# A change to a kernel

A Trainium2 kernel in raw Bass. Each change is traced through the code before it is run; then its result is given, and at the end why.

## The inputs

From the reference program:

~~~python
D_MODEL = 1024
BATCH = 1
SEQ = 512
DEPTH = 2
GRID_W = 64
CTX_LEN = 256
D_SSM = 512
D_FNET = 512
SSM_GROUP = 16
N_SSM_GROUPS = D_SSM // SSM_GROUP
STATE = 64
N_FNET_HEADS = 4
FNET_HEAD = D_FNET // N_FNET_HEADS
D_FF = 2816
N_MOD = 9
EPS = 1e-6
DT_MIN = 1e-3
DT_MAX = 1e-1
POS_BASE = 10000.0
kernel_name = "hybrid_s5_fnet_macaron_adaln_block"
_drawn_inputs = setup_inputs
def setup_inputs(seed: int = 0) -> dict:
    key = jax.random.key(seed)
    ks = jax.random.split(key, 24)
    f32 = jnp.float32
    D = D_MODEL
    G, P, H = N_SSM_GROUPS, STATE, SSM_GROUP
    nrm = lambda k, shape, s: jax.random.normal(k, shape, f32) * s
    n_idx = jnp.arange(P, dtype=f32)
    return {
        "x": nrm(ks[0], (BATCH, SEQ, D), 1.0),
        "c": nrm(ks[1], (BATCH, D), 1.0),
        "ctx": nrm(ks[2], (BATCH, CTX_LEN, D), 1.0),
        "c_ctx": nrm(ks[3], (D,), 1.0),
        "w_ada": nrm(ks[4], (DEPTH, D, N_MOD * D), 0.5 * D ** -0.5),
        "b_ada": nrm(ks[5], (DEPTH, N_MOD * D), 0.01),
        "norm_g": 1.0 + nrm(ks[6], (DEPTH, 6, D), 0.02),
        "ffn1_gu": nrm(ks[7], (DEPTH, D, 2 * D_FF), D ** -0.5),
        "ffn1_down": nrm(ks[8], (DEPTH, D_FF, D), D_FF ** -0.5),
        "ffn2_gu": nrm(ks[9], (DEPTH, D, 2 * D_FF), D ** -0.5),
        "ffn2_down": nrm(ks[10], (DEPTH, D_FF, D), D_FF ** -0.5),
        "w_in": nrm(ks[11], (DEPTH, D, D_SSM + D_FNET), D ** -0.5),
        "w_out": nrm(ks[12], (DEPTH, D_SSM + D_FNET, D), (D_SSM + D_FNET) ** -0.5),
        "ssm_lam_re": -0.5 + nrm(ks[13], (DEPTH, 2, G, P), 0.01),
        "ssm_lam_im": math.pi * n_idx + nrm(ks[14], (DEPTH, 2, G, P), 0.01),
        "ssm_log_dt": jax.random.uniform(ks[15], (DEPTH, 2, G), f32, math.log(DT_MIN), math.log(DT_MAX)),
        "ssm_b_re": nrm(ks[16], (DEPTH, 2, G, P, H), (2 * H) ** -0.5),
        "ssm_b_im": nrm(ks[17], (DEPTH, 2, G, P, H), (2 * H) ** -0.5),
        "ssm_c_re": nrm(ks[18], (DEPTH, 2, G, H, P), 2 ** -0.5),
        "ssm_c_im": nrm(ks[19], (DEPTH, 2, G, H, P), 2 ** -0.5),
        "ssm_d": nrm(ks[20], (DEPTH, D_SSM), 1.0),
        "w_glu": nrm(ks[21], (DEPTH, D_SSM, D_SSM), D_SSM ** -0.5),
        "w_fmix": nrm(ks[22], (DEPTH, N_FNET_HEADS, FNET_HEAD, FNET_HEAD), FNET_HEAD ** -0.5),
    }
def setup_inputs(seed=0):
    import zlib
    import numpy as np
    out = dict(_drawn_inputs(seed))
    spreads = {}
    factors = {'b_ada': 3.746, 'norm_g': 4.388, 'ssm_lam_re': 8.0}
    for name, (base, spread) in spreads.items():
        noise = np.random.default_rng([zlib.crc32(name.encode()), seed]).standard_normal(out[name].shape)
        drawn = base * np.exp(spread * noise) if base else spread * noise
        out[name] = __import__('jax').numpy.asarray(drawn.astype(out[name].dtype))
    for name, factor in factors.items():
        out[name] = (out[name] * factor).astype(out[name].dtype)
    return out
~~~

## The kernel

This version passes the check below. Parts that the changes do not touch are left out, as marked.

~~~python
import math
from contextlib import ExitStack
import numpy as np
import concourse.bass as bass
from concourse import mybir
DEPTH, D, SEQ, CTX = 2, 1024, 512, 256
TOK = SEQ + CTX
FF = 2816
KC = D // 128
FC = FF // 128
NMOD = 9
EPS = 1e-6
# ... lines 13 to 15 left out
GH = 16
# ... lines 17 to 37 left out
LAT, CTXV = 0, 1
def token_segments(tok0):
    return [(CTX, TOK, LAT)] if tok0 else [(0, CTX, CTXV), (CTX, TOK, LAT)]
def build(nc, x, c, ctx_in, c_ctx, w_ada, b_ada, norm_g, ffn1_gu, ffn1_down, ffn2_gu, ffn2_down, w_in, w_out,
# ... lines 42 to 46 left out
    def sb(name, shape, kb, dt=f32):
        return nc.alloc_sbuf_tensor_at(name, shape, dt, offset=BASE + int(kb * K))
    def sem(name):
        return stack.enter_context(nc.semaphore(name))
    def scratch(name, shape):
        return nc.dram_tensor(name, shape, f32, kind="Internal").ap()
    xT = sb("xT", [128, KC, TOK], 0)
    hH = sb("hH", [128, KC, TOK], 24, f32r)
    hL = sb("hL", [128, KC, TOK], 48, f32r)
# ... lines 56 to 67 left out
    ident = keep("ident", [128, 128])
    ones = keep("ones", [128, 8])
    siluC = keep("siluC", [128, KC, 2])
    skipD = keep("skipD", [128, 2, DEPTH, HC])
    coefA = keep("coefA", [128, KC, 2])
    coefS = keep("coefS", [128, KC, 2])
# ... lines 74 to 82 left out
    rstdX = keep("rstdX", [128, 8])
# ... lines 84 to 91 left out
    sq = sb("sq", [128, KC, TOK], 170)
    sgate = sb("sgate", [128, 2, TOK], 194)
    midF = sb("midF", [128, 2, TOK], 200)
    tmpN = sb("tmpN", [128, 2, TOK], 200)
# ... lines 96 to 102 stand in the diff
    ada_early += ada_early[0:2]
    prow = sb("prow", [128, 6, 128], 122)
    pdt = sb("pdt", [128, 4], 125)
    posR = sb("posR", [128, 4, SEQ // GRID_W], 125.25)
# ... lines 107 to 132 left out
    za, zb, zc, zd, zp = (sb(n, [128, QT, NCH], 150 + 3 * i) for i, n in enumerate(("za", "zb", "zc", "zd", "zp")))
# ... lines 134 to 141 left out
    Ws = [sb(f"Ws{q}", [128, 2, QT, 128], kb) for q, kb in enumerate((72, 88, 100, 138))]
    Tz = [sb(f"Tz{q}", [128, QG, 128], kb) for q, kb in enumerate((80, 96, 108, 134))]
# ... lines 144 to 147 left out
    ostage = sb("ostage", [128, 4, D], 24)
    ps = stack.enter_context(nc.psum_tensor("ps", [128, 8, 512], f32))
# ... lines 150 to 159 left out
    w_used = sem("w_used")
# ... lines 161 to 204 left out
    bc_y = sem("bc_y")
    y_norm = sem("y_norm")
    x_new = sem("x_new")
# ... lines 208 to 219 stand in the diff
    rows = sem("rows")
    fmix_in = sem("fmix_in")
    ct_ps = sem("ct_ps")
# ... lines 223 to 269 left out
    made = {"ffn": 0, "mix": 0, "post": 0, "pre": 0, "gen": 0, "spill": 0}
# ... lines 271 to 278 left out
    def make_ffn(tag, layer, gu, down, tok0, ride0, gen):
        nonlocal unit
        F = Section("ffn", FFN_COUNTS)
        F.tag, F.layer, F.tok0, F.ride0, F.base = tag, layer, tok0, ride0, unit
        unit += 6 * (FC // 2)
# ... lines 284 to 290 stand in the diff
        return F
    def make_norm(layer, k, tok0, weight, S=None):
        N = Section("post", {})
        N.spill = S.spill if S else None
        N.layer, N.k, N.tok0, N.weight = layer, k, tok0, weight
        return N
    def make_pre(layer, k, tok0):
        N = Section("pre", {})
        N.layer, N.k, N.tok0, N.sq = layer, k, tok0, sq
        N.banks = (4, 5) if k == 1 else (6, 7)
        return N
    def make_mixer(tag, layer, gen):
        nonlocal unit
        M = Section("mix", MIX_COUNTS)
        M.tag, M.layer, M.base = tag, layer, unit
        unit += 8 + 2 + 8
        M.late = [unit + 2]
        M.gen = gen
        M.spill = make_spill()
        M.tok0 = CTX if layer == DEPTH - 1 else 0
# ... lines 311 to 315 left out
    M0 = make_mixer("m0", 0, F1_0.gen)
    F2_0 = make_ffn("f20", 0, ffn2_gu, ffn2_down, 0, 28, False)
    F1_1 = make_ffn("f11", 1, ffn1_gu, ffn1_down, 0, None, True)
    M1 = make_mixer("m1", 1, F1_1.gen)
# ... lines 320 to 327 left out
    pres = [pre_first] + [p[3] for p in plan[:-1]]
    for p, pre, N in zip(plan, pres, [None] + [p[2] for p in plan]):
        p[1].pre = pre
        p[1].post = p[2]
        pre.after = N
# ... lines 333 to 338 left out
    def seg_ps(bank_ctx, bank_lat, vec):
        return ps[:, bank_lat, 0:SEQ] if vec == LAT else ps[:, bank_ctx, 0:CTX]
    def halves(tok0):
        return [(CTX, SEQ)] if tok0 else [(0, TOK // 2), (TOK // 2, TOK // 2)]
# ... lines 343 to 353 left out
    def split_hi(act, n):
# ... lines 355 to 357 left out
        if n >= SPLIT_SLOTS:
            act.wait_ge(w_used, n - SPLIT_SLOTS + 1)
        nc.scalar.activation(wH[:, n % SPLIT_SLOTS, :], raw[:, n % RAW_SLOTS, :], ACT.Copy).then_inc(w_hi, 1)
    def split_lo(dve, n):
# ... lines 362 to 364 left out
        nc.vector.tensor_tensor(wL[:, n % SPLIT_SLOTS, :], raw[:, n % RAW_SLOTS, :],
                                wH[:, n % SPLIT_SLOTS, :].bitcast(f32), ALU.subtract).then_inc(w_lo, 1)
    def three(pairs, dst, first, last):
        n = 0
        for wh, wl, xh, xl in pairs:
            for a, b in ((wh, xh), (wh, xl), (wl, xh)):
                ins = nc.tensor.matmul(dst, a, b, start=first and n == 0, stop=last and n == 3 * len(pairs) - 1)
                n += 1
        return ins
    def project(tok0, slot, wpairs, xh, xl, shift=0):
        for i, (t0, w) in enumerate(halves(tok0)):
            t0 -= shift
            ins = three([(a, b, xh[:, k, t0:t0 + w], xl[:, k, t0:t0 + w]) for k, (a, b) in enumerate(wpairs)],
                        ps[:, 2 * slot + i, 0:w], True, True)
        return ins
    def wtile(n, cols=128):
        s = n % SPLIT_SLOTS
# ... lines 382 to 396 stand in the diff
            load_unit(sp, F.base + i + 1, F.gu[:, :, FF + f * 128:FF + (f + 1) * 128])
        gate_up(0, 0)
        gate_up(1, 2)
        for s in range(NPH - 1):
            gate_up(2 * s + 2, 4 + 6 * s)
            gate_up(2 * s + 3, 6 + 6 * s)
            if s == 0 and F.gen:
# ... lines 404 to 408 left out
        if F.gen:
            sp.wait_ge(e_store, F.gen.n0["e_store"] + 16 * PIECES)
# ... lines 411 to 416 left out
    def ride_at(F, s, j):
        q = 2 * s + j - F.late_rides
        return F.ride0 + q if F.ride0 is not None and q >= 0 else None
    def last_ride(F, s):
        return F.ride0 + FFN_RIDES - 1 if F.ride0 is not None and F.late_rides and s == NPH - 2 else None
# ... lines 422 to 427 left out
    def ada_steps(dve, R, first, last):
        before = STEPS * (R - FIRST_RIDES)
        w = adaW[:, R % 2]
        stt, ts_ = nc.vector.scalar_tensor_tensor, nc.vector.tensor_scalar
        for i in range(first, last):
            k, v = i // 2, 1 - i % 2
            needed = before + (i if i < 4 else i - 1)
            if needed:
                dve.wait_ge(ada_step, needed)
            if i == 0:
                dve.wait_ge(ada_ready[R % 2], 16 * ((R - FIRST_RIDES) // 2 + 1))
                ins = ts_(adaP[:], w[:, 0], siluC[:, 0, 0:1], None, ALU.mult)
            elif i == 1:
                ins = ts_(w[:, 0], w[:, 0], siluC[:, 0, 1:2], None, ALU.mult)
            else:
                at = w[:, 1 - v]
                ins = stt(at, w[:, k], siluC[:, k, v:v + 1], adaP[:] if i == 3 else at, ALU.mult, ALU.add)
            ins.then_inc(ada_step, 1)
# ... lines 446 to 452 left out
    def ada_turn(pe, R, bank, col):
        pe.wait_ge(ada_rows, R + 1)
        nc.tensor.transpose(ps[:, bank, col:col + 128], modrow[:], ident[:]).then_inc(ada_turned, 1)
    def take_rows(act, R, bank, col):
# ... lines 457 to 461 left out
        for j in range(RIDE):
            ins = nc.scalar.activation(modrow[32 * j:32 * j + 2, :], ps[32 * j:32 * j + 2, bank, col:col + 128], ACT.Copy)
        ins.then_inc(ada_rows, 1)
    def take_turned(act, R, bank, col):
        act.wait_ge(ada_turned, R + 1)
        nc.scalar.activation(modraw[:, R * RIDE:(R + 1) * RIDE, :],
                             ps[:, bank, col:col + 32 * RIDE].rearrange("p (a b) -> p a b", b=32)[:, :, 0:2], ACT.Copy)\
            .then_inc(ada_taken, 1)
    def ada_columns(pe, R, bank, col):
        pe.wait_ge(ada_step, STEPS * (R - FIRST_RIDES + 1))
        for j in range(RIDE):
            for v in range(2):
                ins = nc.tensor.matmul(ps[:, bank, col + 2 * j + v:col + 2 * j + v + 1],
                                       adaW[:, R % 2, 1 - v, j * 128:(j + 1) * 128], ones[:, 0:1], start=True, stop=True)
        ins.then_inc(ada_used, 1)
    def take_columns(act, R, bank, col):
        act.wait_ge(ada_used, R + 1)
        nc.scalar.activation(modraw[:, R * RIDE:(R + 1) * RIDE, :],
                             ps[:, bank, col:col + 2 * RIDE].rearrange("p (a b) -> p a b", b=2), ACT.Copy)\
# ... lines 481 to 487 left out
    def wait_tile(pe, F, g):
        if g < 4:
            pair, part = 0, g
        elif (g - 4) % 12 < 4 and g < 4 + 12 * (NPH - 1):
            pair, part = (g - 4) // 12 + 1, (g - 4) % 12
# ... lines 493 to 497 left out
        if part % 2 == 0:
            pe.wait_ge(gate_read, F.n0["gate_read"] + 2 * pair + part // 2 + 1)
        else:
            pe.wait_ge(up_read, F.n0["up_read"] + 2 * pair + part // 2 + 1)
    def ffn_tensor(pe, F, pre):
        def gate_up(i, g, ride):
# ... lines 504 to 509 left out
            wh, wl = wtile(n)
            project(F.tok0, tile_slot(F, g), [(wh[:, k, :], wl[:, k, :]) for k in range(KC)], hH, hL).then_inc(w_used, 1)
        def down(i, g, p, between=None):
# ... lines 513 to 530 left out
            ins.then_inc(w_used, 2)
        def last_down():
# ... lines 533 to 535 left out
            def part(m, wh, wl, s, first, last):
# ... lines 537 to 546 left out
            for m in range(3):
                part(m, bh, bl, s0 + 1, False, True).then_inc(down_ready, 1)
            for m in range(3, KC - 2):
                wait_tile(pe, F, g + m - F.slots)
                part(m, ah, al, s0, True, False)
                part(m, bh, bl, s0 + 1, False, True).then_inc(down_ready, 1)
# ... lines 553 to 563 left out
            ins.then_inc(w_used, 2)
# ... lines 565 to 586 left out
    def ffn_scalar(act, F, N):
        def next_ride(R):
            if R < F.ride0 + FFN_RIDES:
                ada_dma(act, R)
        if F.ride0 is not None:
            act.wait_ge(h_lo, KC * F.pre.nth + KC)
            next_ride(F.ride0)
            next_ride(F.ride0 + 1)
        def gate(i, g, f, ride):
            act.wait_ge(w_used, F.base + i + 1)
            if ride is not None:
# ... lines 598 to 604 left out
        def up(i, f):
            act.wait_ge(up_read, F.n0["up_read"] + f + 1)
            nc.scalar.activation(midH[:, f % 4, F.tok0:TOK], midF[:, f % 2, F.tok0:TOK], ACT.Copy).then_inc(mid_hi, 1)
# ... lines 608 to 611 left out
        for s in range(NPH - 1):
# ... lines 613 to 616 left out
            piece = s - 1 if F.gen and 1 <= s <= PIECES else None
            if piece is not None:
                gen_take_turned(act, F.layer, F.gen, piece)
            split_hi(act, F.base + 8 + 6 * s + 3)
            split_hi(act, F.base + 9 + 6 * s + 3)
            if F.gen and s == 0:
                gen_take_columns(act, F.gen)
            if piece is not None:
                gen_take_lags(act, F.gen, piece)
# ... lines 626 to 629 left out
    def ffn_vector(dve, F):
        for m in range(KC):
            nc.vector.memset(yT[:, m, F.tok0:TOK], 0.0).then_inc(down_read, 1)
        def up(i, g, f):
            dve.wait_ge(w_used, F.base + i + 1)
# ... lines 635 to 642 left out
            nc.vector.tensor_tensor(midL[:, f % 4, F.tok0:TOK], midF[:, f % 2, F.tok0:TOK],
                                    midH[:, f % 4, F.tok0:TOK].bitcast(f32), ALU.subtract).then_inc(mid_lo, 1)
        def down(i, g, p, ride=None, last=None):
            for m in range(KC):
# ... lines 647 to 650 left out
                if ride is not None:
                    ada_steps(dve, ride, KC + m, KC + m + 1)
                if last is not None and m < 4:
                    ada_steps(dve, last, KC + 2 * m, KC + 2 * m + 2)
                if m < KC - 1:
                    dve.wait_ge(down_ready, F.n0["down_ready"] + 7 * p + m + 1)
                else:
                    dve.wait_ge(w_used, F.base + i + 2)
                if last is not None and m == LAST_RIDE_CHUNK:
                    take_columns_late(dve, last, 2 * tile_slot(F, g + m), TOK // 2)
                dve.wait_ge(down_read, F.n0["down_read"] + 8 * p + m + 1)
                nc.vector.tensor_tensor(sb_pair(yT[:, m, :], F.tok0), ps_pair(tile_slot(F, g + m), F.tok0),
                                        sb_pair(yT[:, m, :], F.tok0), ALU.add).then_inc(down_read, 1)
            if p < NPH - 1:
# ... lines 665 to 674 stand in the diff
                ada_steps(dve, ride_at(F, s, 1), 0, STEPS)
            for j in range(2):
                i, g, f = 4 + 6 * s + 2 * j, 4 + 12 * s + 2 * j, 2 + 2 * s + j
                if j and more:
                    ada_steps(dve, ride_at(F, s + 1, 0), 0, KC)
                elif j and last_ride(F, s) is not None:
                    ada_steps(dve, last_ride(F, s), 0, KC)
# ... lines 682 to 685 left out
        if F.tok0 == 0:
# ... lines 687 to 692 left out
            dve.wait_ge(w_used, F.base + 6 * NPH)
# ... lines 694 to 705 left out
    def gen_sync(sp, l, F):
        sp.wait_ge(x_spill, 16 * F.spill)
        sp.wait_ge(h_lo, KC * F.pre.nth + KC)
        for i, (bt, ct) in enumerate(((b_re, c_re), (b_im, c_im))):
            sp.dma_start(brow[:, i], bt[l].rearrange("d (q g) p h -> (g p) (d q) h", g=2)).then_inc(rows, 16)
            sp.dma_start(crow[:, i], ct[l].rearrange("d (q g) h p -> (g h) (d q) p", g=8)).then_inc(rows, 16)
    def gen_columns(pe, S):
        pe.wait_ge(rows, S.n0["rows"] + 16 * 4)
        idv = ident[:].rearrange("r (a g h) -> r g a h", a=QP, g=2)
# ... lines 715 to 720 left out
    def gen_take_columns(act, S):
        act.wait_ge(ct_ps, S.n0["ct_ps"] + 1)
        nc.scalar.activation(CTr[:].rearrange("p t h -> p (t h)"), ps[:, 6, :], ACT.Copy)
        nc.scalar.activation(CTi[:].rearrange("p t h -> p (t h)"), ps[:, 7, :], ACT.Copy, scale=-1.0).then_inc(ct, 1)
    def gen_turn(pe, S, i):
# ... lines 726 to 730 left out
        for a in range(2):
            for t in range(QP):
                ins = nc.tensor.transpose(ps[:, 6 + a, t * 128:(t + 1) * 128], gV[:, a, t, :], ident[:])
        ins.then_inc(vt_ps, 1)
    def gen_take_turned(act, l, S, i):
        act.wait_ge(vt_ps, S.n0["vt_ps"] + i + 1)
        nc.scalar.activation(gVT[:].rearrange("p a t c -> p a (t c)"), ps[:, 6:8, :], ACT.Copy).then_inc(vt, 1)
        act.wait_ge(vt, S.n0["vt"] + i + 1)
        act.dma_start(piece_of(VT_d, l, i, 128), gVT[:]).then_inc(vt_store, 16)
    def gen_lags(pe, S, i):
# ... lines 741 to 743 left out
        def lag_term(c0, c1, a, dd, rhs, first, last):
            for p in range(QP):
                for g2 in range(2):
                    half = slice(g2 * NST, (g2 + 1) * NST)
                    ins = nc.tensor.matmul(ps[32 * p:32 * p + 32, 6 + g2, c0:c1], Bw[half, a, dd, p, :], rhs(half, a, dd, p),
                                           start=first, stop=last)
# ... lines 750 to 767 left out
    def gen_take_lags(act, S, i):
# ... lines 769 to 773 left out
        nc.scalar.activation(strip[:, :, cols], ps[:, 6:8, cols], ACT.Copy).then_inc(strip_taken, 1)
    def spill_x(pool, S, pre):
        if pre.after:
            wait_x(pool, pre.after, POOL_CHUNKS[-1])
            wait_x(pool, pre.after, DVE_CHUNKS[-1])
# ... lines 779 to 781 left out
        pool.dma_start(x_d, xT[:].rearrange("p k t -> p (k t)")).then_inc(x_spill, 16)
        pool.wait_ge(x_spill, 16 * S.spill)
        pool.wait_ge(h_lo, KC * pre.nth + KC)
    def reload_x(pool):
        pool.dma_start(xT[:].rearrange("p k t -> p (k t)"), x_d).then_inc(x_back, 16)
    def gen_pool(pool, F):
# ... lines 788 to 798 left out
        t1, t2 = (gt[:, i].rearrange("p a c -> p (a c)").rearrange("p (t h) -> p t h", h=GH) for i in range(2))
# ... lines 800 to 907 left out
    def add_squares(pool, N):
# ... lines 909 to 911 left out
        for m, t0, t1, ready, n in parts:
            pool.wait_ge(ready, n)
            ins = nc.gpsimd.tensor_tensor(sumY[:, t0:t1], (sq[:, 0] if m == 1 else sumY)[:, t0:t1], sq[:, m, t0:t1],
# ... lines 915 to 921 left out
    def add_last_squares(dve, N):
        def add(m, t0, t1):
            at = sumY[:, t0:t1]
            return nc.vector.tensor_tensor(at, at, sq[:, m, t0:t1], ALU.add)
# ... lines 926 to 941 left out
    def wait_x(eng, N, m):
        if m in POOL_CHUNKS:
            eng.wait_ge(x_new_pool, len(POOL_CHUNKS) * N.nth + POOL_CHUNKS.index(m) + 1)
        else:
            eng.wait_ge(x_new, len(DVE_CHUNKS) * N.nth + DVE_CHUNKS.index(m) + 1)
    def add_to_x(eng, engine, N, m, done):
        engine.tensor_tensor(xT[:, m, N.tok0:TOK], xT[:, m, N.tok0:TOK], tmpN[:, m % 2, N.tok0:TOK], ALU.add)\
# ... lines 949 to 957 left out
    def stat_matmuls(pe, bank, t0, t1):
        for b in range(t0 // 128, t1 // 128):
            ins = nc.tensor.matmul(ps[:, bank, b:b + 1], sumY[:, b * 128:(b + 1) * 128], ones[:, 0:1],
                                   start=True, stop=True)
        return ins
    STAT = 400
    def spread_matmuls(pe, bank_ctx, bank_lat, tok0, columns):
        for b in range(tok0 // 128, TOK // 128):
            bank, col = (bank_ctx, b * 128) if b < 2 else (bank_lat, b * 128 - CTX)
            ins = nc.tensor.matmul(ps[:, bank, col:col + 128], columns[:, b:b + 1].broadcast_to([128, 128]), ident[:],
                                   start=True, stop=True)
        return ins
    def keep_clock(pe, count):
        for _ in range(count):
# ... lines 972 to 978 stand in the diff
        pe.wait_ge(all_y, N.nth + 1)
        stat_matmuls(pe, 0, N.tok0 or HALF, TOK).then_inc(ss_y, 1)
        keep_clock(pe, 2)
        pe.wait_ge(rs_y, N.nth + 1)
        spread_matmuls(pe, 2, 3, N.tok0, rstd).then_inc(bc_y, 1)
        if S.tag.startswith("f1"):
# ... lines 985 to 990 stand in the diff
            for t0, t1, v in token_segments(N.tok0):
                ins = nc.tensor.matmul(seg_ps(*N.banks, v), ones[:, 0:1].broadcast_to([128, 128]), N.sq[:, m, t0:t1],
# ... lines 993 to 1009 stand in the diff
    def root(act, bank, tok0, nth, ready, done):
        b = tok0 // 128
        act.wait_ge(ready, nth + 1)
        nc.scalar.activation(rstd[:, b:6], ps[:, bank, b:6], ACT.Sqrt, bias=ones[:, 1:2], scale=1.0 / D).then_inc(done, 1)
# ... lines 1014 to 1025 left out
        for n in S.late:
            split_hi(act, n)
    def square_x(act, N, wait_chunk):
        for m in range(KC):
# ... lines 1030 to 1049 stand in the diff
        return modraw[:, at:at + KC, :], adaB[:, at:at + KC].unsqueeze(2).broadcast_to([128, KC, 2])
    def g_chunk(layer, i):
        at = (layer * 6 + i) * KC
        return gT[:, at:at + KC].unsqueeze(2).broadcast_to([128, KC, 2])
# ... lines 1054 to 1059 left out
    def coef_pre(dve, N):
        a, b = mod_chunk(N.layer, 3 * N.k + 1)
        dlink(dve, nc.vector.tensor_tensor(coefA[:], a, b, ALU.add))
        dsync(dve)
        dlink(dve, nc.vector.scalar_tensor_tensor(coefA[:], coefA[:], 1.0, g_chunk(N.layer, 2 * N.k), ALU.add, ALU.mult))
        a, b = mod_chunk(N.layer, 3 * N.k)
        dlink(dve, nc.vector.tensor_tensor(coefS[:], a, b, ALU.add))
    def post_vector(dve, N, S):
# ... lines 1068 to 1070 left out
        nc.vector.reciprocal(rstd[:, b:6], rstd[:, b:6]).then_inc(rs_y, 1)
# ... lines 1072 to 1074 left out
        for m in range(KC):
            if m >= 2:
                wait_x(dve, N, m - 2)
            for t0, t1, v in token_segments(N.tok0):
                ins = nc.vector.scalar_tensor_tensor(tmpN[:, m % 2, t0:t1], yT[:, m, t0:t1], coefP[:, m, v:v + 1],
                                                     seg_ps(2, 3, v), ALU.mult, ALU.mult)
            ins.then_inc(y_norm, 1)
            if m in DVE_CHUNKS:
                dve.wait_ge(y_norm, KC * N.nth + m + 1)
# ... lines 1084 to 1108 stand in the diff
        rest(KC - 1)
    def quarter_scratch(t, layer, q, n):
        return t[layer, q].rearrange("p (a t c) -> p a t c", a=2, t=QT, c=n)
    OUT_SLOTS = (2, 0, 1, 3)
# ... lines 1113 to 1116 left out
    def mix_sync(sp, M, pre):
# ... lines 1118 to 1121 left out
        wide = [slice(j * 256, (j + 1) * 256) for j in range(4)]
# ... lines 1123 to 1125 left out
        def load_units(first, last):
            for i in range(first, last):
# ... lines 1128 to 1151 left out
        load_waits(sp, M.gen)
        sp.wait_ge(w_used, M.base)
# ... lines 1154 to 1157 left out
        sp.wait_ge(h_lo, KC * pre.nth + KC)
# ... lines 1159 to 1172 left out
        sp.wait_ge(w_used, M.base + 8)
# ... lines 1174 to 1191 left out
    STATE_SEGS = ((0, 0, NCH - 1, slice(1, NCH)), (1, 0, CCH - 1, slice(CCH - 2, None, -1)),
# ... lines 1193 to 1217 left out
    def half_k(pe, M, i, n, cols, k0, waits=None, parts=(0, 1)):
        wh, wl = wtile(M.base + n, 256)
        for h, (t0, w) in enumerate(halves(M.tok0)):
# ... lines 1221 to 1228 left out
    def mix_tensor(pe, M, pre):
        l, tok0, c0 = M.layer, M.tok0, M.c0
        first_groups(pe, M.base, 2, pre)
        def proj(m):
            pe.wait_ge(proj_read, M.n0["proj_read"] + m - 1)
            pe.wait_ge(w_lo, M.base + m + 1)
            wh, wl = wtile(M.base + m)
            project(tok0 if m >= HC else 0, m % 2, [(wh[:, k, :], wl[:, k, :]) for k in range(KC)], hH, hL)\
                .then_inc(w_used, 1)
        def state_inputs(q):
# ... lines 1239 to 1242 left out
            else:
                pe.wait_ge(cw, M.gen.n0["cw"] + 1)
# ... lines 1245 to 1281 left out
        def outputs(q):
# ... lines 1283 to 1287 left out
            banks = output_banks(q)
# ... lines 1289 to 1321 left out
        def fourier_half(m):
# ... lines 1323 to 1332 left out
            if m % 2:
                ins.then_inc(w_used, 1)
            else:
                ins.then_inc(of_ps, 1)
        def gate(m):
# ... lines 1338 to 1343 left out
            if m % 2:
                ins.then_inc(w_used, 1)
            else:
                ins.then_inc(glu_ps, 1)
        def state_half(m):
# ... lines 1349 to 1353 left out
            if m % 2:
                ins.then_inc(w_used, 1)
# ... lines 1356 to 1365 left out
        if not tok0:
# ... lines 1367 to 1377 left out
            ins.then_inc(w_used, 1)
# ... lines 1379 to 1396 left out
    def out_done(eng, M, m, units, even, count):
        if m % 2:
            eng.wait_ge(w_used, M.base + units + m // 2 + 1)
        else:
            eng.wait_ge(even, count)
    INPUT_SEGS = ((0, 0, NCH, slice(0, NCH)), (1, 0, CCH, slice(CCH - 1, None, -1)),
                  (1, CCH, NCH, slice(NCH - 1, CCH - 1, -1)))
    def mix_scalar(act, M, N):
        l, tok0, c0 = M.layer, M.tok0, M.c0
        T = TOK - tok0
        act.wait_ge(cw_ps, M.gen.n0["cw_ps"] + 1)
        nc.scalar.activation(CW[:].rearrange("p n a d -> p (n a d)"), ps[:, 6:8, :].rearrange("p b c -> p (b c)"),
                             ACT.Copy).then_inc(cw, 1)
        def proj(m):
            act.wait_ge(w_used, M.base + m + 1)
# ... lines 1412 to 1442 left out
        def take_channels(n):
# ... lines 1444 to 1448 left out
            nc.scalar.activation(PQ[:, n % 2, 6 - nb:6].rearrange("p b a d -> p (b a d)"),
                                 ps[:, 1:1 + nb // 2, :].rearrange("p b c -> p (b c)"), ACT.Copy).then_inc(pq, 1)
# ... lines 1451 to 1483 left out
        def round_g(q):
            act.wait_ge(y_back[q], M.n0["y_back"] + 16 * QG)
            nc.scalar.activation(hH[:, q, tok0:TOK], G[:, q, 0:T], ACT.Copy).then_inc(g_hi, 1)
        def take_fourier(m):
            i, n = (m, 8 + m // 2) if m < 6 else (4 + m, 13)
            if m % 2:
                act.wait_ge(w_used, M.base + n + 1)
            else:
                act.wait_ge(of_ps, M.n0["of_ps"] + m // 2 + 1)
            nc.scalar.activation(sb_pair(yT[:, m, :], tok0), ps_pair(out_tile(i), tok0), ACT.Copy).then_inc(of_read, 1)
            if m % 2:
                split_hi(act, M.base + n + 3)
        def gate(m):
            n = 11 + m // 2
            if m % 2:
                act.wait_ge(w_used, M.base + n + 1)
# ... lines 1500 to 1507 left out
        def cat(m):
            act.wait_ge(gated, M.n0["gated"] + m + 1)
            if m == 0:
                act.wait_ge(w_used, M.base + 13)
# ... lines 1512 to 1537 left out
    def mix_vector(dve, M, pre):
        l, tok0, c0 = M.layer, M.tok0, M.c0
# ... lines 1540 to 1549 left out
        def turn(q):
# ... lines 1551 to 1563 left out
            tt(zc[:], zc[:], zr, ALU.subtract).then_inc(turned, 1)
# ... lines 1565 to 1608 left out
        def rest_g(m):
            dve.wait_ge(g_hi, M.n0["g_hi"] + m + 1)
            tt(hL[:, m, tok0:TOK], G[:, m, 0:T], hH[:, m, tok0:TOK].bitcast(f32), ALU.subtract).then_inc(g_lo, 1)
# ... lines 1612 to 1614 left out
        def cat_rest(m):
            dve.wait_ge(cat_hi, M.n0["cat_hi"] + m + 1)
            tt(by_chunk(hL, m, tok0), zt[:, m, 0:T].rearrange("p (t c) -> p t c", t=T8),
               by_chunk(hH, m, tok0).bitcast(f32), ALU.subtract).then_inc(cat_lo, 1)
        def add_half(m):
            if m % 2:
                dve.wait_ge(w_used, M.base + 15 + m // 2)
# ... lines 1622 to 1643 left out
        for m in range(KC):
            if m == 3:
                coef_post(dve, M.post)
            if m == KC - 2 and not tok0:
# ... lines 1648 to 1651 left out
                dve.wait_ge(w_used, M.base + 18)
# ... lines 1653 to 1677 left out
    def start_pool(pool):
        nc.gpsimd.memset(ident[:], 0.0).then_inc(s_id, 1)
        nc.gpsimd.memset(ones[:], 1.0).then_inc(s_id, 1)
        nc.gpsimd.memset(modrow[:], 0.0).then_inc(s_id, 1)
        pool.wait_ge(s_id, 3)
        nc.gpsimd.affine_select(out=ident[:], in_=ident[:], compare_op=ALU.not_equal, fill=1.0, base=0,
                                pattern=[[-1, 128]], channel_multiplier=1).then_inc(s_id, 1)
        nc.gpsimd.memset(ones[:, 1:2], EPS).then_inc(s_id, 1)
        pool.wait_ge(s_id, 5)
        plink(pool, nc.gpsimd.tensor_tensor(mask[:], ident[:, 0:GH], ident[:, 32:32 + GH], ALU.add))
        plink(pool, nc.gpsimd.tensor_tensor(mask[:], mask[:], ident[:, 64:64 + GH], ALU.add))
        plink(pool, nc.gpsimd.tensor_tensor(mask[:], mask[:], ident[:, 96:96 + GH], ALU.add))
        for R in range(FIRST_RIDES):
# ... lines 1691 to 1695 left out
    def start_tensor(pe):
# ... lines 1697 to 1699 left out
        nc.tensor.transpose(ps[:, 6, 0:128], prow[:, 0, :], ident[:])
        nc.tensor.transpose(ps[:, 6, 128:256], prow[:, 5, :], ident[:])
        nc.tensor.transpose(ps[:, 6, 256:352], prow[0:96, 1, :], ident[0:96, 0:96])
        nc.tensor.transpose(ps[:, 6, 384:416], prow[0:32, 4, :], ident[0:32, 0:32])
        for l in range(DEPTH):
            ins = nc.tensor.transpose(ps[:, 7, 128 * l:128 * l + 72], prow[0:72, 2 + l, :], ident[0:72, 0:72])
        ins.then_inc(s_parps, 1)
        pe.wait_ge(s_xin, 32)
        for m in range(KC):
# ... lines 1709 to 1711 left out
            for b in range(6):
                bank, col = (2 * (m % 2), b * 128) if b < 2 else (2 * (m % 2) + 1, b * 128 - CTX)
                ins = nc.tensor.transpose(ps[:, bank, col:col + 128], xin[:, b, m * 128:(m + 1) * 128], ident[:])
            ins.then_inc(s_xps, 1)
        pe.wait_ge(s_xctx, KC)
        pe.wait_ge(s_xlat, KC)
        pe.wait_ge(s_silu, 2)
        pe.wait_ge(s_parT, 3)
# ... lines 1720 to 1728 stand in the diff
            ada_ride(pe, R, R % 4, 0)
            if R:
                ada_turn(pe, R - 1, 4 + (R - 1) % 2, 128 * ((R - 1) // 2))
        ada_turn(pe, FIRST_RIDES - 1, 4 + (FIRST_RIDES - 1) % 2, 128 * ((FIRST_RIDES - 1) // 2))
    def start_scalar(act):
# ... lines 1734 to 1736 left out
        nc.scalar.activation(lamT[:].rearrange("p a c -> p (a c)"), ps[:, 6, 0:256], ACT.Copy).then_inc(s_lam, 1)
        nc.scalar.activation(gT[:], ps[:, 6, 256:352], ACT.Copy).then_inc(s_parT, 1)
        nc.scalar.activation(adaB[:].rearrange("p (l m) -> p l m", l=DEPTH),
                             ps[:, 7, 0:256].rearrange("p (l m) -> p l m", l=DEPTH)[:, :, 0:72], ACT.Copy).then_inc(s_parT, 1)
        nc.scalar.activation(skipD[:].rearrange("p g l q -> p (g l q)"), ps[:, 6, 400:416], ACT.Copy).then_inc(s_parT, 1)
# ... lines 1742 to 1745 left out
        nc.scalar.activation(r8[:], lamT[:, 1, 0:64], ACT.Exp, scale=float(T8)).then_inc(s_trig, 1)
        act.wait_ge(s_red, 1)
        nc.scalar.activation(lt[:, 3, :], lt[:, 2, :], ACT.Sin).then_inc(s_trig, 1)
        nc.scalar.activation(lt[:, 4, :], lt[:, 2, :], ACT.Sin, scale=0.5).then_inc(s_trig, 1)
        for m in range(KC):
            act.wait_ge(s_xps, m + 1)
            nc.scalar.activation(xT[:, m, 0:CTX], ps[:, 2 * (m % 2), 0:CTX], ACT.Copy).then_inc(s_xctx, 1)
        act.wait_ge(s_xctx, KC)
        square_x(act, pres[0], lambda m: act.wait_ge(s_xlat, m + 1))
        pre_scalar(act, pres[0])
        for n in range(SPLIT_SLOTS):
            split_hi(act, n)
        for R in range(FIRST_RIDES):
# ... lines 1759 to 1762 left out
    def start_vector(dve):
# ... lines 1764 to 1773 left out
        d(ts_(lt[:, 1, :], lt[:, 1, :], MAGIC, None, ALU.subtract))
# ... lines 1775 to 1778 left out
        for m in range(KC):
# ... lines 1780 to 1787 left out
            tt(xT[:, m, CTX:TOK].rearrange("p (r c) -> p r c", c=GRID_W),
# ... lines 1789 to 1791 left out
        t0, t1, t2, t3 = (lt[:, 6 + i, :] for i in range(4))
# ... lines 1793 to 1798 left out
        def product(o_r, o_i, ar, ai, br, bi):
            dlink(dve, tt(t0, ar, br, ALU.mult))
            dlink(dve, tt(t1, ai, bi, ALU.mult))
            dlink(dve, tt(t2, ar, bi, ALU.mult))
            d(tt(t3, ai, br, ALU.mult))
            dlink(dve, tt(o_r, t0, t1, ALU.subtract))
# ... lines 1805 to 1811 left out
        d(tt(t1, li, li, ALU.mult))
        d(tt(t0, t0, t1, ALU.add))
        d(nc.vector.reciprocal(lt[:, 11, :], t0))
# ... lines 1815 to 1823 left out
        d(tt(t1, lt[:, 14, :], lt[:, 14, :], ALU.mult))
        d(tt(t0, t0, t1, ALU.add))
        d(ts_(t0, t0, -0.5, 1.5, ALU.mult, ALU.add))
        dlink(dve, tt(P8R[:], lt[:, 13, :], t0, ALU.mult))
        dlink(dve, tt(P8I[:], lt[:, 14, :], t0, ALU.mult))
        dsync(dve)
# ... lines 1830 to 1835 stand in the diff
        pre_vector(dve, pres[0])
    def end_tensor(pe, N):
        wait_x(pe, N, POOL_CHUNKS[-1])
        wait_x(pe, N, DVE_CHUNKS[-1])
        for b in range(4):
            if b >= 2:
                pe.wait_ge(s_ocp, b - 1)
            for m in range(KC):
                bank = 4 + 2 * (b % 2) + m // 4
                ins = nc.tensor.transpose(ps[:, bank, (m % 4) * 128:(m % 4) * 128 + 128],
                                          xT[:, m, CTX + b * 128:CTX + (b + 1) * 128], ident[:])
            ins.then_inc(s_ops, 1)
    def end_scalar(act, N):
        for b in range(4):
            act.wait_ge(s_ops, b + 1)
            bank = 4 + 2 * (b % 2)
            nc.scalar.activation(ostage[:, b, :], ps[:, bank:bank + 2, :].rearrange("p b c -> p (b c)"), ACT.Copy)\
# ... lines 1853 to 1858 left out
    with stack:
        block = stack.enter_context(nc.Block())
        @block.sync
        def _(sp):
            start_sync(sp)
            for (kind, S, _, _), pre in zip(plan, pres):
                (ffn_sync if kind == "ffn" else lambda e, s: mix_sync(e, s, pre))(sp, S)
            end_sync(sp)
        @block.gpsimd
        def _(pool):
            start_pool(pool)
            for (kind, S, N, nxt), pre in zip(plan, pres):
                if kind == "mix":
                    mix_pool(pool, S, pre)
                elif S.gen:
# ... lines 1874 to 1877 left out
        def _(pe):
            start_tensor(pe)
            for (kind, S, N, nxt), pre in zip(plan, pres):
                (ffn_tensor if kind == "ffn" else mix_tensor)(pe, S, pre)
                post_tensor(pe, N, S)
                if nxt:
                    pre_tensor(pe, nxt)
            end_tensor(pe, plan[-1][2])
        @block.scalar
        def _(act):
            start_scalar(act)
            add_shift(act, pres[0])
            for kind, S, N, nxt in plan:
                (ffn_scalar if kind == "ffn" else mix_scalar)(act, S, N)
                post_scalar(act, N, S)
                if nxt:
                    square_x(act, nxt, lambda m: wait_x(act, N, m))
                    pre_scalar(act, nxt)
                    add_shift(act, nxt)
            end_scalar(act, plan[-1][2])
        @block.vector
        def _(dve):
            start_vector(dve)
            for (kind, S, N, nxt), pre in zip(plan, pres):
                if kind == "ffn":
                    ffn_vector(dve, S)
                else:
                    mix_vector(dve, S, pre)
# ... lines 1906 to 1911 stand in the diff
        'w_in', 'w_out', 'ssm_lam_re', 'ssm_lam_im', 'ssm_log_dt', 'ssm_b_re', 'ssm_b_im', 'ssm_c_re', 'ssm_c_im',
        'ssm_d', 'w_glu', 'w_fmix']
def shape_tables():
    quarter = D // 4
# ... lines 1916 to 1934 left out
def kernel(**inputs):
# ... lines 1936 to 1944 left out
    args.append(nc.dram_tensor("out_0_dram", (1, SEQ, D), f32, kind="ExternalOutput").ap())
# ... lines 1946 to 1948 left out
~~~

## The check

Each version is built for the chip and then run in the instruction-level simulator with its race detector on. The run must end, and the outputs must be finite and agree with the reference within bounds. A version can fail by a data race, a semaphore race, a deadlock, NaN or inf, wrong values, a read of memory that it has not written, or a refusal by the build. The simulator fills memory that was never written with NaN and refuses most reads of bytes that still belong to an earlier tile.

## Change 1, to the kernel above

~~~diff
--- before.py
+++ after.py
@@ -96,7 +96,9 @@
     adaP = sb("adaP", [128, RIDE * 128], 206)
     modrow = sb("modrow", [128, 128], 206)
     sumY = sb("sumY", [128, TOK], 194)
-    rmsX = sb("rmsX", [128, TOK], 197)
+    BLOCKS = TOK // 32
+    rowX = sb("rowX", [128, BLOCKS], 197)
+    rootX = sb("rootX", [128, BLOCKS], 197.125)
     xin = sb("xin", [128, 6, D], 146)
     sq_first = sb("sq_first", [128, KC, TOK], 146)
     ada_early = [adaW[:, 0], adaW[:, 1]] + [sb(f"ada_early{i}", [128, KC, RIDE * 128], 24 + 12 * i)[:] for i in range(4)]
@@ -208,12 +210,12 @@
     x_new_pool = sem("x_new_pool")
     sq_x = sem("sq_x")
     ss_x = sem("ss_x")
-    rows_taken = sem("rows_taken")
     cols_x = sem("cols_x")
     sd_x = sem("sd_x")
     rs_x = sem("rs_x")
     bc_x = sem("bc_x")
     h_tmp = sem("h_tmp")
+    h_tmp_ctx, h_hi_ctx = sem("h_tmp_ctx"), sem("h_hi_ctx")
     h_hi = sem("h_hi")
     h_lo = sem("h_lo")
     proj_read = sem("proj_read")
@@ -284,7 +286,7 @@
         F.late = [unit + 1, unit + 2]
         F.gen = Section("gen", GEN_COUNTS) if gen else None
         F.spill = make_spill() if gen else None
-        F.late_rides = 1 if gen else 0
+        F.late_rides = 0 if ride0 is None else 1
         F.slots = 3 if gen else 4
         F.gu = gu[layer].rearrange("(k p) n -> p k n", p=128)
         F.down = down[layer].rearrange("(f p) n -> p f n", p=128)
@@ -382,15 +384,18 @@
         return (wH[:, s, :].rearrange("p (k c) -> p k c", c=cols), wL[:, s, :].rearrange("p (k c) -> p k c", c=cols))
     def first_groups(pe, base, count, pre):
         pe.wait_ge(w_lo, base + count)
-        for k in range(KC):
-            pe.wait_ge(h_lo, KC * pre.nth + k + 1)
-            for u in range(count):
-                wh, wl = wtile(base + u)
-                for i, (t0, w) in enumerate(halves(pre.tok0)):
-                    ins = three([(wh[:, k, :], wl[:, k, :], hH[:, k, t0:t0 + w], hL[:, k, t0:t0 + w])],
-                                ps[:, 2 * u + i, 0:w], k == 0, k == KC - 1)
-                if k == KC - 1:
-                    ins.then_inc(w_used, 1)
+        lead = KC - 3
+        order = [(k, u) for k in range(lead) for u in range(count)]
+        order += [(k, u) for u in range(count) for k in range(lead, KC)]
+        for k, u in order:
+            if u == 0:
+                pe.wait_ge(h_lo, KC * pre.nth + k + 1)
+            wh, wl = wtile(base + u)
+            for i, (t0, w) in enumerate(halves(pre.tok0)):
+                ins = three([(wh[:, k, :], wl[:, k, :], hH[:, k, t0:t0 + w], hL[:, k, t0:t0 + w])],
+                            ps[:, 2 * u + i, 0:w], k == 0, k == KC - 1)
+            if k == KC - 1:
+                ins.then_inc(w_used, 1)
     def ffn_sync(sp, F):
         def gate_up(f, i):
             load_unit(sp, F.base + i, F.gu[:, :, f * 128:(f + 1) * 128])
@@ -665,10 +670,12 @@
                 split_lo(dve, F.base + i + 3)
                 split_lo(dve, F.base + i + 4)
         for j in range(2):
-            if F.ride0 is not None:
+            if F.ride0 is not None and F.gen:
                 ada_steps(dve, F.ride0, j * KC, (j + 1) * KC)
             split_lo(dve, F.base + 2 * j + 3)
             up(2 * j + 1, 2 * j + 1, j)
+            if F.ride0 is not None and not F.gen:
+                ada_steps(dve, F.ride0, j * KC, (j + 1) * KC)
         for s in range(NPH - 1):
             more = F.ride0 is not None and s < NPH - 2
             if F.ride0 is not None and 2 * s + 1 > F.late_rides:
@@ -972,7 +979,7 @@
             nc.tensor.matmul(ps[:, 1, 0:128], ident[:], ident[:], start=True, stop=True)
     def post_tensor(pe, N, S):
         pe.wait_ge(sq_y, KC * N.nth + 6)
-        keep_clock(pe, 7)
+        keep_clock(pe, 9)
         if N.tok0 == 0:
             pe.wait_ge(all_half, N.nth + 1)
             stat_matmuls(pe, 0, 0, HALF)
@@ -985,6 +992,8 @@
             head_weights(pe, S.gen)
         else:
             keep_clock(pe, 10)
+        wait_x(pe, N, 0)
+        keep_clock(pe, 3)
     def pre_tensor(pe, N):
         for m in range(KC):
             pe.wait_ge(sq_x, KC * N.nth + m + 1)
@@ -993,17 +1002,13 @@
                                        start=m == 0, stop=m == KC - 1)
         ins.then_inc(ss_x, 1)
         if N.after:
+            keep_clock(pe, 5)
+            pre_spread(pe, N)
+            keep_clock(pe, 4)
+            pe.wait_ge(h_tmp, KC * N.nth + 1)
             keep_clock(pe, 3)
-            pre_columns(pe, N)
+            pe.wait_ge(h_hi, KC * N.nth + 1)
             keep_clock(pe, 2)
-            pre_spread(pe, N)
-            keep_clock(pe, 8)
-    def pre_columns(pe, N):
-        pe.wait_ge(rows_taken, N.nth + 1)
-        for b in range(N.tok0 // 128, TOK // 128):
-            ins = nc.tensor.matmul(ps[:, N.banks[0], STAT + b:STAT + b + 1], rmsX[:, b * 128:(b + 1) * 128], ident[:, 0:1],
-                                   start=True, stop=True)
-        ins.then_inc(cols_x, 1)
     def pre_spread(pe, N):
         pe.wait_ge(rs_x, N.nth + 1)
         spread_matmuls(pe, *N.banks, N.tok0, rstdX).then_inc(bc_x, 1)
@@ -1030,20 +1035,24 @@
             wait_chunk(m)
             nc.scalar.activation(N.sq[:, m, N.tok0:TOK], xT[:, m, N.tok0:TOK], ACT.Square).then_inc(sq_x, 1)
     def pre_scalar(act, N):
-        act.wait_ge(ss_x, N.nth + 1)
-        for t0, t1, v in token_segments(N.tok0):
-            ins = nc.scalar.activation(rmsX[:, t0:t1], seg_ps(*N.banks, v), ACT.Copy)
-        ins.then_inc(rows_taken, 1)
-        b = N.tok0 // 128
+        b = N.tok0 // 32
         act.wait_ge(cols_x, N.nth + 1)
-        nc.scalar.activation(rstdX[:, b:6], ps[:, N.banks[0], STAT + b:STAT + 6], ACT.Sqrt, bias=ones[:, 1:2], scale=1.0 / D)\
+        nc.scalar.activation(rootX[:, b:BLOCKS], rowX[:, b:BLOCKS], ACT.Sqrt, bias=ones[:, 1:2], scale=1.0 / D)\
             .then_inc(sd_x, 1)
     def add_shift(act, N):
         for m in range(KC):
-            act.wait_ge(h_tmp, KC * N.nth + m + 1)
+            if m or N.tok0:
+                act.wait_ge(h_tmp, KC * N.nth + m + 1)
             for t0, t1, v in token_segments(N.tok0):
+                if m == 0 and N.tok0 == 0:
+                    if v == CTXV:
+                        act.wait_ge(h_tmp_ctx, N.nth + 1)
+                    else:
+                        act.wait_ge(h_tmp, KC * N.nth + 1)
                 ins = nc.scalar.activation(hH[:, m, t0:t1], tmpN[:, m % 2, t0:t1], ACT.Identity,
                                            bias=coefS[:, m, v:v + 1])
+                if m == 0 and N.tok0 == 0 and v == CTXV:
+                    ins.then_inc(h_hi_ctx, 1)
             ins.then_inc(h_hi, 1)
     def mod_chunk(layer, i):
         at = (layer * NMOD + i) * KC
@@ -1084,25 +1093,51 @@
                 add_to_x(dve, nc.vector, N, m, x_new)
         for n in S.late:
             split_lo(dve, n)
+    def flip_rows(dve, N):
+        dve.wait_ge(ss_x, N.nth + 1)
+        for t0, t1, v in token_segments(N.tok0):
+            ins = nc.vector.tensor_reduce(rowX[:, t0 // 32:t1 // 32], seg_ps(*N.banks, v).rearrange("p (b i) -> p b i", i=32),
+                                          mybir.AxisListType.X, ALU.max, apply_transpose=True)
+        ins.then_inc(cols_x, 1)
     def inverse_x(dve, N):
         dve.wait_ge(sd_x, N.nth + 1)
         b = N.tok0 // 128
-        nc.vector.reciprocal(rstdX[:, b:6], rstdX[:, b:6]).then_inc(rs_x, 1)
+        blocks = rootX[:].rearrange("p (b q) -> p q b", q=4)
+        for q in range(4):
+            part = slice(32 * q, 32 * q + 32)
+            ins = nc.vector.reciprocal(rstdX[part, b:6], blocks[part, q, b:6])
+        ins.then_inc(rs_x, 1)
     def pre_vector(dve, N):
         dve.wait_ge(bc_x, N.nth + 1)
         dsync(dve)
+        def scaled(m, t0, t1, v):
+            return nc.vector.scalar_tensor_tensor(tmpN[:, m % 2, t0:t1], xT[:, m, t0:t1], coefA[:, m, v:v + 1],
+                                                  seg_ps(*N.banks, v), ALU.mult, ALU.mult)
+        def low(m, t0, t1, v):
+            return nc.vector.scalar_tensor_tensor(hL[:, m, t0:t1], tmpN[:, m % 2, t0:t1], coefS[:, m, v:v + 1],
+                                                  hH[:, m, t0:t1].bitcast(f32), ALU.add, ALU.subtract)
         def rest(m):
             dve.wait_ge(h_hi, KC * N.nth + m + 1)
             for t0, t1, v in token_segments(N.tok0):
-                ins = nc.vector.scalar_tensor_tensor(hL[:, m, t0:t1], tmpN[:, m % 2, t0:t1], coefS[:, m, v:v + 1],
-                                                     hH[:, m, t0:t1].bitcast(f32), ALU.add, ALU.subtract)
+                ins = low(m, t0, t1, v)
             ins.then_inc(h_lo, 1)
-        for m in range(KC):
+        first = 0
+        if N.tok0 == 0:
+            c, l = token_segments(0)
+            scaled(0, *c).then_inc(h_tmp_ctx, 1)
+            scaled(0, *l).then_inc(h_tmp, 1)
+            dve.wait_ge(h_hi_ctx, N.nth + 1)
+            low(0, *c)
+            scaled(1, *c)
+            dve.wait_ge(h_hi, KC * N.nth + 1)
+            low(0, *l).then_inc(h_lo, 1)
+            scaled(1, *l).then_inc(h_tmp, 1)
+            first = 2
+        for m in range(first, KC):
             if m >= 2:
                 dve.wait_ge(h_lo, KC * N.nth + m - 1)
             for t0, t1, v in token_segments(N.tok0):
-                ins = nc.vector.scalar_tensor_tensor(tmpN[:, m % 2, t0:t1], xT[:, m, t0:t1], coefA[:, m, v:v + 1],
-                                                     seg_ps(*N.banks, v), ALU.mult, ALU.mult)
+                ins = scaled(m, t0, t1, v)
             ins.then_inc(h_tmp, 1)
             if m >= 1:
                 rest(m - 1)
@@ -1720,9 +1755,7 @@
         pe.wait_ge(s_lam, 1)
         pre_tensor(pe, pres[0])
         for R in range(FIRST_RIDES):
-            if R == 1:
-                pre_columns(pe, pres[0])
-            elif R == 2:
+            if R == 2:
                 pre_spread(pe, pres[0])
             if R >= 4:
                 pe.wait_ge(ada_rows, R - 3)
@@ -1830,6 +1863,7 @@
         for n in range(SPLIT_SLOTS):
             split_lo(dve, n)
         dve.wait_ge(s_parT, 3)
+        flip_rows(dve, pres[0])
         inverse_x(dve, pres[0])
         dve.wait_ge(ada_taken, 2 * KC // RIDE + 1)
         coef_pre(dve, pres[0])
@@ -1906,6 +1940,7 @@
                 post_vector(dve, N, S)
                 if nxt:
                     coef_pre(dve, nxt)
+                    flip_rows(dve, nxt)
                     inverse_x(dve, nxt)
                     pre_vector(dve, nxt)
 _INS = ['x', 'c', 'ctx', 'c_ctx', 'w_ada', 'b_ada', 'norm_g', 'ffn1_gu', 'ffn1_down', 'ffn2_gu', 'ffn2_down',
~~~

### Trace

1. The hunks in order.
 - `rmsX` (3 KiB at 197) becomes `rowX` and `rootX`, each [128, 24] fp32 of 96 bytes, at 197 and 197.125.
 - Semaphore `rows_taken` goes; `h_tmp_ctx` and `h_hi_ctx` come.
 - `F.late_rides` now depends on `ride0`.
 - `first_groups` gets a new (k, u) order over banks `2 * u + i`.
 - `ffn_vector` prologue: the place of `ada_steps` for sections without `gen`.
 - `post_tensor` and `pre_tensor`: more `keep_clock` on bank 1, new waits on x chunk 0, `h_tmp`, `h_hi`; `pre_columns` is gone.
 - `pre_scalar`: the copy of the PSUM row is gone, and a root of `rowX` into `rootX` follows a wait on `cols_x`.
 - `add_shift`: context and latent of chunk 0 are split.
 - `flip_rows` is new on VectorE and increments `cols_x`; `inverse_x` scatters `rootX` into `rstdX`; `pre_vector` peels chunks 0 and 1.
 - Start and main loop: `pre_columns` at R == 1 is gone; `flip_rows` stands before `inverse_x`.

2. Placement. `sumY` takes 768 * 4 = 3072 bytes, 194 to 197. `rowX` ends 96 bytes past 197, below `rootX` at +128 bytes, which ends at +224. `sgate` (194 to 200) covers both. Does a later gate overwrite them too soon? `rowX` is read by ScalarE before `sd_x`, `rootX` by VectorE before `rs_x`, and the next section's products need `bc_x`, `h_tmp` and `h_lo` after those. The gate on ScalarE waits `w_used`. This closes.

3. `late_rides`. `F2_0` has `ride0` 28 without `gen`, so the value goes from 0 to 1. At s=0, `2 * s + 1 > F.late_rides` is 1 > 1, false. `ride_at(F, 0, 1)` gives q=0, ride 28, whose 16 steps are the prologue's. At s=0, j=1, `ride_at(F, 1, 0)` gives q=1, ride 29. A middle trip, s=5, gives q=9 and q=10. At s=9 (NPH = 11 if phases are pairs of the 22 chunks), j=1 gives q=18, and `last_ride` then gives `F.ride0 + FFN_RIDES - 1`. The sequence has no gap if `FFN_RIDES` is 20. Its definition and the PE side of the late ride are left out, so nothing more can be claimed. `F1_1` has no ride, so its value of 0 does nothing.

4. Prologue of `ffn_vector`. The steps now follow `up(1, 1, 0)` and `up(3, 3, 1)`. Can `up` wait on a ride that PE has not passed? It waits on `w_used` of tiles from the prologue, and the first ride comes at s=0, j=1. All 16 steps are issued before the loop over s. The suspicion closes.

5. `first_groups`. `lead` is 5. Pairs go (0,0), (0,1), ... (4, count-1), then (5,0), (6,0), (7,0), then (5,1), (6,1), (7,1). The waits happen at u == 0 for k=5, 6, 7, so all eight `h_lo` increments have been seen before u=1 continues. Each (u, i) has its own bank, with start only at k=0. `w_used` rises in u order, as before. This closes.

6. PSUM users of the new clock matmuls. `ps[:, 1, 0:128]` is bank 1; the post broadcast is in 2 and 3, the pre broadcast in 4 and 5 or 6 and 7. `flip_rows` reads only `N.banks`. `wait_x(pe, N, 0)` follows `bc_y`, on which the update of x depends, so it adds no cycle. In `pre_tensor` the `h_tmp` wait comes after `pre_spread`, and the `h_hi` wait follows that.

7. Values in `flip_rows`. The all-ones matmul leaves the same row on every partition. A reduction over 32 columns with a 32 by 32 transpose puts the sum for token `32 * b + p % 32` in `rowX[p, b]`. `inverse_x` takes partitions 32q to 32q+31 and block 4b+q: token 128b+32q+r, which is what `rstdX[32q+r, b]` needs. Full tokens use blocks 0 to 23, latent only 8 to 23, and `pre_scalar` starts at `N.tok0 // 32` = 8. The input is a single PSUM tensor, legal for VectorE. The Trainium skill does not say whether `tensor_reduce` takes `apply_transpose`; the name reads as a builder argument.

8. `pre_vector` peel at tok0 = 0. `scaled(0, c)` increments `h_tmp_ctx`; ScalarE waits it, writes `hH` context and increments `h_hi_ctx`; VectorE waits that before `low(0, *c)`. The latent part goes through `h_tmp` +1 and `h_hi` +1. `scaled(1, ...)` uses the other `tmpN` slot. At m=2 the wait `KC * N.nth + 1` on `h_lo` orders the reuse of slot 0. Totals per norm are eight for `h_tmp`, `h_hi` and `h_lo`. This closes.

9. The chain in the main loop. PE: `ss_x`. VectorE: `flip_rows` waits it, gives `cols_x`. ScalarE: `pre_scalar` waits that, gives `sd_x`. VectorE: `inverse_x`, `rs_x`. PE: `pre_spread`. In steady state ScalarE goes from `square_x` to `pre_scalar`, and VectorE from `post_vector` through `coef_pre` to `flip_rows`. No printed line of VectorE there needs ScalarE past `pre_scalar`. No cycle appears.

10. The same chain at the start is the new part: `cols_x` used to come from PE, at R == 1, and now comes from VectorE. Where does ScalarE stand? `start_scalar` has, unchanged:
 `pre_scalar(act, pres[0])`
 `for n in range(SPLIT_SLOTS): split_hi(act, n)`
 So ScalarE's stream stops at `act.wait_ge(cols_x, N.nth + 1)`, that is `cols_x >= 1`, before any `split_hi`. `w_hi` is 0.

11. Where does VectorE stand? `start_vector` has
 `for n in range(SPLIT_SLOTS): split_lo(dve, n)`
 `dve.wait_ge(s_parT, 3)`
 `flip_rows(dve, pres[0])`
 The only increment of `cols_x` is in `flip_rows`, after all the `split_lo` calls. `split_lo(0)` subtracts `wH[:, 0, :]`, which `split_hi(0)` writes with `.then_inc(w_hi, 1)`. The first three lines of `split_lo` are left out. The printed producer increments `w_hi` for this read across two engines, and without a wait on it even the passing version would race on `wH`. So the wait `w_hi >= n + 1` stands there in effect.

12. Does anything else raise either semaphore? `pre_columns`, the old producer of `cols_x`, is deleted with its call. `w_hi` comes from `split_hi` alone; the calls for n = 0 upward are those in `start_scalar`, behind `pre_scalar`. Hence VectorE waits for `w_hi >= 1`, ScalarE for `cols_x >= 1`, and each increment lies behind the other's wait. PE stops at R == 2 in `pre_spread` on `rs_x`, which never comes.

13. Did the earlier order escape this? There `pre_scalar` needed `ss_x` and then `cols_x` from PE. PE's `pre_tensor` needed `sq_x`, issued by ScalarE before `pre_scalar`, and `pre_columns` needed `rows_taken` from ScalarE itself. VectorE was needed only for `rs_x`, after `sd_x`. The cycle is new.

14. Weighing. The cycle at the start holds on every schedule and comes before any main section. The late ride in `F2_0` and the transposed reduction are only unseen risks, the latter a small chance of a refusal at build. The forecast is a hang during the start.

Verdict before the run: it deadlocks (chance of passing: 4 in 100).

### Result

The version deadlocked.

~~~text
DeadlockException: Deadlock detected!
simulate(): machine quiescent with 50 timeline(s) still parked — deadlock:
  core 0 I-1107: parked on SemWait { wait: SyncWait { sync_type: semaphore, id: 152, ant_name: Some("h_lo"), wait_mode: sem_ge_imm, wait_value: Some(8), wait_reg: None }, receive_overhead_ns: 35 }
  core 0 I-186: parked on SemWait { wait: SyncWait { sync_type: semaphore, id: 104, ant_name: Some("w_lo"), wait_mode: sem_ge_imm, wait_value: Some(1), wait_reg: None }, receive_overhead_ns: 0 }
  core 0 I-19849: parked on SemWait { wait: SyncWait { sync_type: semaphore, id: 144, ant_name: Some("cols_x"), wait_mode: sem_ge_imm, wait_value: Some(1), wait_reg: None }, receive_overhead_ns: 8 }
  core 0 I-22315: parked on SemWait { wait: SyncWait { sync_type: semaphore, id: 103, ant_name: Some("w_hi"), wait_mode: sem_ge_imm, wait_value: Some(1), wait_reg: None }, receive_overhead_ns: 7 }
[cut]
~~~

## Trying a fix

Steps 10 to 12 found this fault. I-19849, parked on `cols_x` for 1, is ScalarE's `pre_scalar`; I-22315, on `w_hi` for 1, is the wait of `split_lo(0)` on VectorE. The rest printed is downstream; the message is cut. `flip_rows` must precede the start's splits.

~~~diff
--- before.py
+++ after.py
@@ -1861,8 +1861,8 @@
         dlink(dve, tt(P8I[:], lt[:, 14, :], t0, ALU.mult))
         dsync(dve)
+        flip_rows(dve, pres[0])
         for n in range(SPLIT_SLOTS):
             split_lo(dve, n)
         dve.wait_ge(s_parT, 3)
-        flip_rows(dve, pres[0])
         inverse_x(dve, pres[0])
         dve.wait_ge(ada_taken, 2 * KC // RIDE + 1)
~~~

`flip_rows` needs only `ss_x`, whose printed sources (`square_x`, then `pre_tensor`) precede `pre_scalar` and do not need the splits. ScalarE then passes `cols_x` and reaches `split_hi`, which feeds `split_lo`. No count or placement changes. In the main loop `post_scalar` splits its late units before `pre_scalar`, so no twin cycle appears. The late ride of `F2_0`, with its tensor side unprinted, and the transposed reduction remain as faults that the hang may have hidden. Chance of passing: 77 in 100.

The patched version passed the check.

The run confirms the order at the start; the patched version was not run on a chip. The patch cures the cycle and keeps the change. It gives up no overlap: `split_lo` already needed `split_hi`, behind `pre_scalar`. Tying `w_hi` to `split_lo(0)` rested on left-out lines. "`flip_rows` must precede the start's splits" is too strong: `split_hi` before `pre_scalar` would likely break the cycle too. No hunk was tested alone.

## Why change 1 failed

The deciding rule comes from code and message: each stream meets its waits in program order, so an increment that stands behind a wait cannot serve what that wait depends on. Before the change PE made `cols_x` from work that ScalarE had already issued, so the splits could stand ahead of `inverse_x` on VectorE. A chip would hang too (not run); the Trainium skill's page "Debugging Trainium Hangs" lists an unsatisfiable set of semaphore waits among the usual causes.

The trace in hindsight. Steps 10 to 12 decided it. Step 11 inferred the wait in `split_lo` from the printed increment, since those lines are left out; the message bears it out.

Step 13 is false in "VectorE was needed only for `rs_x`": `square_x` at the start waits `s_xlat`, as PE does before `pre_tensor`, and it stands for the latent part of `xT`, which VectorE writes. That work precedes the `split_lo` loop, so the old order still had no cycle there.

Step 12 is also wrong about where PE stops. At R == 1 the start loop already calls `ada_turn(pe, R - 1, ...)`, which waits `ada_rows` >= 1. That increment is in `take_rows` on ScalarE; its call is left out but likely stands in the ride loop behind `pre_scalar`. PE then gets no further than that, short of `pre_spread` at R == 2. The cycle itself is unaffected.

In step 7 "the sum" can only be the token's sum of squares, which the row already holds. `flip_rows` reduces with `ALU.max`, and the maximum picks the right token's value because all partitions hold the same row.

Step 3 left the late ride partly to unseen lines; the patched version keeps that change and passes. It also builds and agrees with `apply_transpose=True`, which closes step 7's doubt for the build and simulator.

To carry over. When the producer of a semaphore moves to another engine, follow each call site, start-up included, and check that nothing ahead of the new increment in that engine's stream needs, directly or through a third engine, work the waiting engine issues after its wait.
